# A change to a kernel

A Trainium2 kernel in Tile. Each change is traced through the code before it is run; then its result is given, and at the end why.

## The inputs

From the reference program:

~~~python
D_MODEL = 1024
BATCH = 1
SEQ = 256
DEPTH = 1
HGRN_HEADS = 8
HGRN_DK = D_MODEL // HGRN_HEADS
HGRN_DV = D_MODEL // HGRN_HEADS
HGRN_CHUNK = 64
MOBA_HEADS = 8
MOBA_HD = D_MODEL // MOBA_HEADS
MOBA_BLOCK = 256
MOBA_TOPK = 3
MOBA_QCHUNK = 16
ROPE_THETA = 10000.0
D_FF = ((8 * D_MODEL + 3 * 256 - 1) // (3 * 256)) * 256
N_PROJ = 2 * HGRN_HEADS * HGRN_DK + 2 * HGRN_HEADS * HGRN_DV + 3 * MOBA_HEADS * MOBA_HD + 2 * D_MODEL
DN_ALPHA = (2.0 * DEPTH) ** 0.25
DN_BETA = (8.0 * DEPTH) ** -0.25
LN_EPS = 1e-5
RMS_EPS = 1e-6
kernel_name = 'hybrid_hgrn2_moba_deepnorm'
_drawn_inputs = setup_inputs
def setup_inputs(seed: int = 0) -> dict:
    key = jax.random.key(seed)
    ks = jax.random.split(key, 16)
    def nrm(k, shape, scale):
        return jax.random.normal(k, shape, jnp.float32) * scale
    d_a = HGRN_HEADS * HGRN_DV
    d_b = MOBA_HEADS * MOBA_HD
    return {
        'x': nrm(ks[0], (BATCH, SEQ, D_MODEL), 1.0),
        'w_in': nrm(ks[1], (DEPTH, D_MODEL, N_PROJ), D_MODEL ** -0.5),
        'lb_logits': nrm(ks[2], (DEPTH + 1, HGRN_HEADS * HGRN_DK), 0.1),
        'hgrn_norm_w': 1.0 + nrm(ks[3], (DEPTH, d_a), 0.02),
        'w_branch_a': nrm(ks[4], (DEPTH, d_a, D_MODEL), d_a ** -0.5),
        'w_branch_b': nrm(ks[5], (DEPTH, d_b, D_MODEL), d_b ** -0.5),
        'b_gate': nrm(ks[6], (DEPTH, 2 * D_MODEL), 0.1),
        'w_out': nrm(ks[7], (DEPTH, D_MODEL, D_MODEL), D_MODEL ** -0.5 * DN_BETA),
        'ln1_w': 1.0 + nrm(ks[8], (DEPTH, D_MODEL), 0.02),
        'ln1_b': nrm(ks[9], (DEPTH, D_MODEL), 0.02),
        'w_ffn_in': nrm(ks[10], (DEPTH, D_MODEL, 2 * D_FF), D_MODEL ** -0.5),
        'w_ffn_down': nrm(ks[11], (DEPTH, D_FF, D_MODEL), D_FF ** -0.5 * DN_BETA),
        'ln2_w': 1.0 + nrm(ks[12], (DEPTH, D_MODEL), 0.02),
        'ln2_b': nrm(ks[13], (DEPTH, D_MODEL), 0.02),
    }
def setup_inputs(seed=0):
    import zlib
    import numpy as np
    out = dict(_drawn_inputs(seed))
    spreads = {}
    factors = {'lb_logits': 8.0,
     'hgrn_norm_w': 24.97,
     'b_gate': 7.994,
     'ln1_w': 2.88,
     'ln1_b': 2.726,
     'ln2_w': 24.012,
     'ln2_b': 22.881,
     'w_branch_b': 3.19}
    for name, (base, spread) in spreads.items():
        noise = np.random.default_rng([zlib.crc32(name.encode()), seed]).standard_normal(out[name].shape)
        drawn = base * np.exp(spread * noise) if base else spread * noise
        out[name] = jnp.asarray(drawn.astype(out[name].dtype))
    for name, factor in factors.items():
        out[name] = (out[name] * factor).astype(out[name].dtype)
    return out
~~~

## The kernel

This version passes the check below.

~~~python
import math
from contextlib import ExitStack
import numpy as np
import concourse.bass as bass
import concourse.tile as tile
from concourse import mybir
from concourse._compat import with_exitstack
F32 = mybir.dt.float32
F32R = mybir.dt.float32r
U32 = mybir.dt.uint32
AF = mybir.ActivationFunctionType
ALU = mybir.AluOpType
PSUM = bass.MemoryType.PSUM
P = 128
T = 256
NT = T // P
D = 1024
KC = D // P
H = 8
FF = 2816
NF = FF // P
LEVELS = 7
ALPHA = 2.0 ** 0.25
LN_EPS = 1e-5
RMS_EPS = 1e-6
SCALE = P ** -0.5
NEG = -1e30
LOOKAHEAD = 3
START = (1, 1, 2, 2, 2)
WARM = 12
HOLD_OUT = 0
EARLY = 4
HOLD_IN = 2
HOLD_DOWN = 3
TR1 = 2
C_ID = 0
C_COS = C_ID + P
C_SIN = C_COS + T
C_CAUSAL = C_SIN + T
C_MASK = C_CAUSAL + 3 * P
C_END = C_MASK + LEVELS * P
ORDER = np.concatenate([np.arange(P), np.arange(T - 1, P - 1, -1)])
def shape_constants():
    c = np.zeros((P, C_END), np.float32)
    i = np.arange(P)
    c[:, C_ID:C_ID + P] = np.eye(P, dtype=np.float32)
    c[:, C_CAUSAL:C_CAUSAL + P] = np.where(i[None, :] <= i[:, None], 0.0, NEG)
    c[:, C_CAUSAL + 2 * P:C_MASK] = np.where(i[None, :] >= i[:, None], 0.0, NEG)
    half = P // 2
    inv = np.float32(10000.0) ** (-np.arange(half, dtype=np.float32) / np.float32(half))
    ang = np.arange(T, dtype=np.float32)[:, None] * inv.astype(np.float32)[None, :]
    cos = np.cos(ang.astype(np.float64)).astype(np.float32)[ORDER].T
    sin = np.sin(ang.astype(np.float64)).astype(np.float32)[ORDER].T
    c[:, C_COS:C_COS + T] = np.concatenate([cos, cos], 0)
    c[:, C_SIN:C_SIN + T] = np.concatenate([-sin, sin], 0)
    for l in range(LEVELS):
        n = 2 ** l
        b, r = i >> (l + 1), (i >> l) & 1
        m = (b[:, None, None, None] == np.arange(64 // n)[None, :, None, None]) & \
            (r[:, None, None, None] == np.arange(2)[None, None, :, None]) & np.ones((1, 1, 1, n), bool)
        c[:, C_MASK + l * P:C_MASK + (l + 1) * P] = m.reshape(P, P)
    return c
@with_exitstack
def hybrid_layer_kernel(ctx: ExitStack, tc, x, xT, vecs, w_in, w_branch_a, w_branch_b, w_out, ln1_w, ln1_b,
                        w_ffn_in, w_ffn_down, ln2_w, ln2_b, consts, out):
    nc = tc.nc
    pool = lambda name, bufs, **kw: ctx.enter_context(tc.tile_pool(name=name, bufs=bufs, **kw))
    cp = pool("cp", 1)
    wraw = pool("wraw", 3)
    whi = pool("whi", 4)
    wlo = pool("wlo", 4)
    big = pool("big", 12)
    sm = pool("sm", 2)
    klp = pool("klp", 1)
    mm = pool("mm", 4, space=PSUM)
    aux = pool("aux", 4, space=PSUM)
    def slot(name, dt=F32):
        return big.tile([P, 2048], dt, tag="s8", name=name)
    def r32(ap):
        return ap.bitcast(F32)
    loads = []
    def add(src, held=False):
        loads.append((src, held))
    W = w_in[0]
    def cols(w, c0, n=256):
        return w[:, c0:c0 + n].rearrange("(k p) c -> p k c", p=P)
    def rows(w, k0, kn, c0, n):
        return w[k0 * P:(k0 + kn) * P, c0:c0 + n].rearrange("(k p) c -> p k c", p=P)
    def feat_plan(w, c0, n):
        for c in range(c0, c0 + n, 256):
            add(cols(w, c))
    def tok_plan(w, c0, n):
        for c in range(c0, c0 + n, 512):
            add(rows(w, 0, 4, c, 512))
            add(rows(w, 4, 4, c, 512))
    feat_plan(W, 1024, 1024)
    feat_plan(W, 0, 1024)
    tok_plan(W, 2048, 1024)
    feat_plan(W, 3072, 1024)
    feat_plan(W, 8192, 1024)
    feat_plan(W, 7168, 1024)
    for c in range(2):
        feat_plan(W, 5120 + c * 512, 512)
        feat_plan(W, 4096 + c * 512, 512)
        tok_plan(W, 6144 + c * 512, 512)
    feat_plan(w_branch_a[0], 0, 1024)
    feat_plan(w_branch_b[0], 0, 1024)
    for k in range(0, KC, 2):
        add(rows(w_out[0], k, 2, 0, 1024), k < HOLD_OUT)
    for j in range(0, NF, 2):
        add(cols(w_ffn_in[0], j * P), j < HOLD_IN)
        add(cols(w_ffn_in[0], FF + j * P), j < HOLD_IN)
    for k in range(0, NF, 2):
        add(rows(w_ffn_down[0], k, 2, 0, 1024))
    ready = []
    state = {"next": 0}
    def split(dst_h, dst_l, src):
        nc.scalar.copy(dst_h, src)
        nc.vector.tensor_sub(dst_l, src, r32(dst_h))
    def ks_of(pieces):
        at = np.cumsum((0,) + tuple(pieces))
        return [slice(int(a), int(b)) for a, b in zip(at[:-1], at[1:])]
    def stage(pieces=None, eng=nc.vector):
        i = state["next"]
        if i >= len(loads):
            return
        state["next"] += 1
        src, held = loads[i]
        k = src.shape[1]
        view = lambda z: z.rearrange("p (k c) -> p k c", k=k)
        raw = view(wraw.tile([P, 2048], F32, tag="raw", name=f"raw{i}"))
        if held:
            h, l = view(slot(f"wh{i}", F32R)), view(slot(f"wl{i}", F32R))
        else:
            h = view(whi.tile([P, 2048], F32R, tag="h", name=f"wh{i}"))
            l = view(wlo.tile([P, 2048], F32R, tag="l", name=f"wl{i}"))
        for ks in ks_of(pieces or (k,)):
            nc.sync.dma_start(raw[:, ks, :], src[:, ks, :])
            nc.scalar.copy(h[:, ks, :], raw[:, ks, :])
            yield
            eng.tensor_sub(l[:, ks, :], raw[:, ks, :], r32(h[:, ks, :]))
            yield
        ready.append((h, l))
    def fetch(ahead=LOOKAHEAD):
        while state["next"] < len(loads) and len(ready) < 1 + ahead:
            for _ in stage((4, 4) if 0 < state["next"] < 4 else None):
                pass
            if state["next"] == 4:
                nc.sync.dma_start(cst, consts)
        return ready.pop(0)
    def prefetch(n):
        for _ in range(n):
            for _ in stage():
                pass
    xTr = slot("xTr").rearrange("p (k t) -> p k t", k=KC)
    xTh = slot("xTh", F32R).rearrange("p (k t) -> p k t", k=KC)
    xTl = slot("xTl", F32R).rearrange("p (k t) -> p k t", k=KC)
    idle = cp.tile([P, P], F32, tag="idle", name="idle")
    nc.vector.memset(idle, 0.0)
    warm = aux.tile([P, P], F32, tag="aux", name="warm")
    for _ in range(WARM):
        nc.tensor.matmul(warm, idle, idle, start=True, stop=True)
    act = cp.tile([P, 2], F32, tag="act", name="act")
    nc.vector.memset(act, 0.0)
    nc.scalar.activation(act[:, 0:1], act[:, 1:2], AF.Exp)
    vec = cp.tile([P, 5 * H], F32, tag="vec", name="vec")
    first = stage(START)
    for i, ks in enumerate(ks_of(START)):
        nc.sync.dma_start(xTr[:, ks, :], xT[:, ks, :])
        split(xTh[:, ks, :], xTl[:, ks, :], xTr[:, ks, :])
        next(first)
        next(first)
    list(first)
    nc.sync.dma_start(vec, vecs)
    cst = cp.tile([P, C_END], F32, tag="cst", name="cst")
    ident = cst[:, C_ID:C_ID + P]
    causal = cst[:, C_CAUSAL:C_MASK]
    cos = cst[:, C_COS:C_COS + T]
    sin = cst[:, C_SIN:C_SIN + T]
    masks = cst[:, C_MASK:C_END].bitcast(U32).rearrange("p (l t) -> p l t", l=LEVELS)
    half = cp.tile([P, 4], F32, tag="half", name="half")
    nc.vector.memset(half, -0.5)
    nw = vec[:, 16:24]
    bg = vec[:, 24:40]
    lbm = cp.tile([P, 4 * H], F32, tag="lbm", name="lbm")
    nc.vector.tensor_max(lbm[:, 0:H], vec[:, 0:H], vec[:, H:2 * H])
    nc.vector.tensor_sub(lbm[:, H:2 * H], vec[:, 0:H], lbm[:, 0:H])
    nc.vector.tensor_sub(lbm[:, 2 * H:3 * H], vec[:, H:2 * H], lbm[:, 0:H])
    lbe = cp.tile([P, 4 * H], F32, tag="lbe", name="lbe")
    nc.scalar.activation(lbe[:, 0:2 * H], lbm[:, H:3 * H], AF.Exp)
    nc.vector.tensor_add(lbe[:, 2 * H:3 * H], lbe[:, 0:H], lbe[:, H:2 * H])
    nc.vector.reciprocal(lbe[:, 3 * H:4 * H], lbe[:, 2 * H:3 * H])
    lb = cp.tile([P, 2 * H], F32, tag="lb", name="lb")
    nc.vector.tensor_mul(lb[:, 0:H], lbe[:, 0:H], lbe[:, 3 * H:4 * H])
    nc.vector.tensor_scalar(lb[:, H:2 * H], lb[:, 0:H], -1.0, 1.0, op0=ALU.mult, op1=ALU.add)
    def feat_pair(name, ah=None, al=None):
        ah, al = (xTh, xTl) if ah is None else (ah, al)
        wh, wl = fetch()
        ps = mm.tile([P, 2, T], F32, tag="mm", name=name)
        for f in range(2):
            feat_steps(ps[:, f, :], wh, wl, f, ah, al, range(KC))
        return ps
    def feat_steps(ps, wh, wl, f, ah, al, ks):
        wcol = slice(f * P, (f + 1) * P)
        for k in ks:
            nc.tensor.matmul(ps, wh[:, k, wcol], ah[:, k, :], start=(k == 0), stop=False)
            nc.tensor.matmul(ps, wh[:, k, wcol], al[:, k, :], start=False, stop=False)
            nc.tensor.matmul(ps, wl[:, k, wcol], ah[:, k, :], start=False, stop=(k == KC - 1))
    def feat_first(name):
        wh, wl = fetch()
        pss = [mm.tile([P, T], F32, tag="mm", name=f"{name}{f}") for f in range(2)]
        for k in range(KC):
            for f in range(2):
                feat_steps(pss[f], wh, wl, f, xTh, xTl, (k,))
        return pss
    def tok_chunk(name, evac):
        pss = [mm.tile([P, 512], F32, tag="mm", name=f"{name}_{t}") for t in range(NT)]
        for q in range(2):
            wh, wl = fetch()
            for t in range(NT):
                ts = slice(t * P, (t + 1) * P)
                for k in range(4):
                    kk = 4 * q + k
                    nc.tensor.matmul(pss[t], xTh[:, kk, ts], wh[:, k, :], start=(kk == 0), stop=False)
                    nc.tensor.matmul(pss[t], xTl[:, kk, ts], wh[:, k, :], start=False, stop=False)
                    nc.tensor.matmul(pss[t], xTh[:, kk, ts], wl[:, k, :], start=False, stop=(kk == KC - 1))
            yield
        for t in range(NT):
            evac(t, pss[t])
    halves = lambda z: z.rearrange("p (u h t) -> p u h t", u=NT, h=H)
    Fg, Kt, Qg = halves(slot("Fg")), halves(slot("Kt")), halves(slot("Qg"))
    by_half = lambda ps: ps.rearrange("p (u t) -> p u t", u=NT)
    def forget(h, ps):
        nc.scalar.activation(Kt[:, :, h, :], by_half(ps), AF.Sigmoid, scale=-1.0)
        nc.scalar.activation(Fg[:, :, h, :], by_half(ps), AF.Sigmoid)
        nc.vector.tensor_scalar(Fg[:, :, h, :], Fg[:, :, h, :], lb[:, H + h:H + h + 1], lb[:, h:h + 1],
                                op0=ALU.mult, op1=ALU.add)
    for f, ps in enumerate(feat_first("hf0")):
        forget(f, ps)
    for j in range(1, 4):
        ps = feat_pair(f"hf{j}")
        for f in range(2):
            forget(2 * j + f, ps[:, f, :])
    for j in range(4):
        ps = feat_pair(f"hq{j}")
        sg = sm.tile([P, 2, T], F32, tag="sg", name=f"sgq{j}")
        nc.scalar.activation(sg, ps, AF.Sigmoid)
        for f in range(2):
            h = 2 * j + f
            nc.vector.scalar_tensor_tensor(Qg[:, :, h, :], by_half(ps[:, f, :]), lb[:, H + h:H + h + 1],
                                           by_half(sg[:, f, :]), op0=ALU.mult, op1=ALU.mult)
    hv = slot("hv").rearrange("p (t d) -> p t d", t=NT)
    hgs = slot("hgs").rearrange("p (h t) -> p h t", h=H)
    yah = slot("yah", F32R).rearrange("p (h t) -> p h t", h=H)
    yal = slot("yal", F32R).rearrange("p (h t) -> p h t", h=H)
    def free_view(ap, offset, dims):
        return bass.AP(ap.tensor, ap.offset + offset, [ap.ap[0]] + dims)
    def earlier(z, n, h0=0, nh=H):
        return free_view(z, h0 * P, [[P, nh], [2 * n, 64 // n], [H * P + n, NT], [1, n]])
    def later(z, n, h0=0, nh=H):
        return free_view(z, h0 * P + n, [[P, nh], [2 * n, 64 // n], [H * P - n, NT], [1, n]])
    def hgrn_steps():
        Qt, SD = halves(slot("Qt")), halves(slot("SD"))
        Tt = slot("Tt")
        for g in range(H // 2):
            ps = aux.tile([P, NT, 2, P], F32, tag="aux", name=f"sd{g}")
            for u in range(NT):
                for a in range(2):
                    h = 2 * g + a
                    nc.tensor.matmul(ps[:, u, a, :], Kt[:, u, h, :], Qg[:, u, h, :], start=True, stop=True)
            nc.vector.tensor_tensor(SD[:, :, 2 * g:2 * g + 2, :], ps,
                                    ident[:, None, None, :].to_broadcast([P, NT, 2, P]), op=ALU.mult)
        nc.vector.tensor_mul(Qt, Qg, Fg)
        yield
        tot, size = Fg, NT * H * P
        off = 0
        for l in range(LEVELS):
            n = 2 ** l
            nb = 64 // n
            KL = klp.tile([P, H, P], F32, tag="kl", name=f"kl{l}")
            nc.scalar.copy(KL.rearrange("p h (b u i) -> p h b u i", u=NT, i=n), earlier(Kt, n))
            for g in range(2):
                ps = aux.tile([P, 4, P], F32, tag="aux", name=f"sc{l}_{g}")
                for a in range(4):
                    h = 4 * g + a
                    nc.tensor.matmul(ps[:, a, :], KL[:, h, :], later(Qt, n, h, 1), start=True, stop=True)
                m = masks[:, l, :].rearrange("p (b u i) -> p b u i", u=NT, i=n)
                nc.vector.copy_predicated(later(SD, n, 4 * g, 4),
                                          m[:, None, :, :, :].to_broadcast([P, 4, nb, NT, n]),
                                          ps.rearrange("p a (b u i) -> p a b u i", u=NT, i=n))
            first = free_view(tot, 0, [[2, H * nb], [size // NT + 1, NT], [0, n]])
            second = free_view(tot, 1, [[2, H * nb], [size // NT - 1, NT], [0, n]])
            flat = lambda z: z.rearrange("p h b u i -> p (h b) u i")
            nc.vector.tensor_mul(flat(later(Qt, n)), flat(later(Qt, n)), first)
            nc.vector.tensor_mul(flat(earlier(Kt, n)), flat(earlier(Kt, n)), second)
            if l < LEVELS - 1:
                nxt = Tt[:, off:off + size // 2]
                nc.vector.tensor_mul(nxt, free_view(tot, 0, [[2, size // 2]]), free_view(tot, 1, [[2, size // 2]]))
                off += size // 2
                tot, size = nxt, size // 2
            yield
        SL = klp.tile([P, H, P], F32, tag="kl", name="SL")
        for g in range(2):
            ps = aux.tile([P, 4, P], F32, tag="aux", name=f"sc7_{g}")
            for a in range(4):
                nc.tensor.matmul(ps[:, a, :], Kt[:, 0, 4 * g + a, :], Qt[:, 1, 4 * g + a, :], start=True, stop=True)
            nc.scalar.copy(SL[:, 4 * g:4 * g + 4, :], ps)
        yield
        on = slot("on").rearrange("p (t d) -> p t d", t=NT)
        for g in range(2):
            for u in range(NT):
                ps = aux.tile([P, 4, P], F32, tag="aux", name=f"o{g}{u}")
                for a in range(4):
                    h = 4 * g + a
                    hd = slice(h * P, (h + 1) * P)
                    if u == 1:
                        nc.tensor.matmul(ps[:, a, :], SL[:, h, :], hv[:, 0, hd], start=True, stop=False)
                    nc.tensor.matmul(ps[:, a, :], SD[:, u, h, :], hv[:, u, hd], start=(u == 0), stop=True)
                sq = sm.tile([P, 4, P], F32, tag="sg", name=f"sq{g}{u}")
                nc.scalar.activation(sq, ps, AF.Square)
                st = sm.tile([P, 12], F32, tag="ost", name=f"ost{g}{u}")
                nc.vector.reduce_sum(st[:, 0:4], sq, axis=mybir.AxisListType.X)
                nc.vector.tensor_scalar(st[:, 4:8], st[:, 0:4], 1.0 / P, RMS_EPS, op0=ALU.mult, op1=ALU.add)
                nc.gpsimd.tensor_tensor(st[:, 8:12], st[:, 4:8], half, op=ALU.pow)
                dst = on[:, u, g * 512:(g + 1) * 512].rearrange("p (a d) -> p a d", a=4)
                nc.vector.tensor_tensor(dst, ps, st[:, 8:12, None].to_broadcast([P, 4, P]), op=ALU.mult)
            yield
            for j in range(2):
                h0 = 4 * g + 2 * j
                pt = aux.tile([P, 2, T], F32, tag="aux", name=f"ot{g}{j}")
                for a in range(2):
                    for u in range(NT):
                        hd = slice((h0 + a) * P, (h0 + a + 1) * P)
                        nc.tensor.transpose(pt[:, a, u * P:(u + 1) * P], on[:, u, hd], ident)
                ya = sm.tile([P, 2, T], F32, tag="sg", name=f"ya{g}{j}")
                nc.vector.tensor_mul(ya, pt, hgs[:, h0:h0 + 2, :])
                split(yah[:, h0:h0 + 2, :], yal[:, h0:h0 + 2, :], ya)
        yield
    class Steps:
        def __init__(self):
            self.gens = []
        def step(self, n=1):
            for _ in range(n):
                while self.gens:
                    try:
                        next(self.gens[0])
                        break
                    except StopIteration:
                        self.gens.pop(0)
        def drain(self):
            while self.gens:
                self.step()
    side = Steps()
    side.gens.append(hgrn_steps())
    side.step()
    for c in range(2):
        for _ in tok_chunk(f"hi{c}", lambda t, ps: nc.scalar.copy(hv[:, t, c * 512:(c + 1) * 512], ps)):
            side.step()
    for j in range(4):
        ps = feat_pair(f"hg{j}")
        sg = sm.tile([P, 2, T], F32, tag="sg", name=f"sgg{j}")
        nc.scalar.activation(sg, ps, AF.Sigmoid)
        for f in range(2):
            h = 2 * j + f
            nc.vector.scalar_tensor_tensor(hgs[:, h, :], ps[:, f, :], nw[:, h:h + 1], sg[:, f, :],
                                           op0=ALU.mult, op1=ALU.mult)
        side.step()
    def gates(name, b0):
        g = slot(name).rearrange("p (c t) -> p c t", c=KC)
        for j in range(4):
            ps = feat_pair(f"{name}{j}")
            for f in range(2):
                c = 2 * j + f
                nc.scalar.activation(g[:, c, :], ps[:, f, :], AF.Sigmoid, bias=bg[:, b0 + c:b0 + c + 1])
            side.step()
        return g
    gb = gates("gb", KC)
    ga = gates("ga", 0)
    side.drain()
    qT = slot("qT").rearrange("p (h t) -> p h t", h=H)
    kT = slot("kT").rearrange("p (h t) -> p h t", h=H)
    mv = slot("mv").rearrange("p (t d) -> p t d", t=NT)
    ybh = slot("ybh", F32R).rearrange("p (h t) -> p h t", h=H)
    ybl = slot("ybl", F32R).rearrange("p (h t) -> p h t", h=H)
    def rope_pair(nm, dst, j):
        ps = feat_pair(f"m{nm}{j}")
        hs = slice(2 * j, 2 * j + 2)
        bc = lambda z: z[:, None, :].to_broadcast([P, 2, T])
        tmp = sm.tile([P, 2, T], F32, tag="sg", name=f"rt{nm}{j}")
        nc.scalar.copy(tmp[0:64], ps[64:P])
        nc.scalar.copy(tmp[64:P], ps[0:64])
        nc.vector.tensor_mul(dst[:, hs, :], ps, bc(cos))
        nc.gpsimd.tensor_mul(tmp, tmp, bc(sin))
        nc.gpsimd.tensor_add(dst[:, hs, :], dst[:, hs, :], tmp)
    def moba_head(h):
        ps = aux.tile([P, 3 * P], F32, tag="aux", name=f"s{h}")
        nc.tensor.matmul(ps[:, 0:P], qT[:, h, 0:P], kT[:, h, 0:P], start=True, stop=True)
        nc.tensor.matmul(ps[:, P:3 * P], qT[:, h, P:T], kT[:, h, :], start=True, stop=True)
        s = sm.tile([P, 3 * P], F32, tag="ms", name=f"ms{h}")
        st = sm.tile([P, 8], F32, tag="st", name=f"st{h}")
        nc.vector.tensor_tensor(s, ps, causal, op=ALU.add)
        nc.vector.reduce_max(st[:, 0:1], s[:, 0:P], axis=mybir.AxisListType.X)
        nc.vector.reduce_max(st[:, 1:2], s[:, P:3 * P], axis=mybir.AxisListType.X)
        nc.vector.tensor_scalar(st[:, 2:4], st[:, 0:2], -SCALE, None, op0=ALU.mult)
        p = s
        nc.scalar.activation(p[:, 0:P], s[:, 0:P], AF.Exp, bias=st[:, 2:3], scale=SCALE, accum_out=st[:, 4:5])
        nc.scalar.activation(p[:, P:3 * P], s[:, P:3 * P], AF.Exp, bias=st[:, 3:4], scale=SCALE, accum_out=st[:, 5:6])
        nc.vector.reciprocal(st[:, 6:8], st[:, 4:6])
        nc.vector.tensor_scalar(p[:, 0:P], p[:, 0:P], st[:, 6:7], None, op0=ALU.mult)
        nc.vector.tensor_scalar(p[:, P:3 * P], p[:, P:3 * P], st[:, 7:8], None, op0=ALU.mult)
        yield
        pt = aux.tile([P, 3 * P], F32, tag="aux", name=f"pt{h}")
        for b in range(3):
            nc.tensor.transpose(pt[:, b * P:(b + 1) * P], p[:, b * P:(b + 1) * P], ident)
        pT = sm.tile([P, 3 * P], F32, tag="pT", name=f"pT{h}")
        nc.scalar.copy(pT, pt)
        hd = slice(h * P, (h + 1) * P)
        po = aux.tile([P, T], F32, tag="aux", name=f"po{h}")
        nc.tensor.matmul(po, mv[:, 0, hd], pT[:, 0:T], start=True, stop=False)
        nc.tensor.matmul(po[:, P:T], mv[:, 1, hd], pT[:, 2 * P:3 * P], start=False, stop=True)
        split(ybh[:, h, :], ybl[:, h, :], po)
        yield
    def moba_heads(h0):
        heads = [moba_head(h) for h in range(h0, h0 + 4)]
        next(heads[0])
        for i in range(4):
            if i < 3:
                next(heads[i + 1])
            next(heads[i])
            yield
    for c in range(2):
        for j in range(2 * c, 2 * c + 2):
            rope_pair("k", kT, j)
            side.step()
        for j in range(2 * c, 2 * c + 2):
            rope_pair("q", qT, j)
            side.step()
        for _ in tok_chunk(f"mv{c}", lambda t, ps: nc.scalar.copy(mv[:, t, c * 512:(c + 1) * 512], ps)):
            side.step()
        side.gens.append(moba_heads(4 * c))
    for j in range(4):
        side.step()
        ps = feat_pair(f"za{j}", yah, yal)
        cs = slice(2 * j, 2 * j + 2)
        nc.vector.tensor_mul(ga[:, cs, :], ps, ga[:, cs, :])
    side.drain()
    mTh = slot("mTh", F32R).rearrange("p (k t) -> p k t", k=KC)
    mTl = slot("mTl", F32R).rearrange("p (k t) -> p k t", k=KC)
    for j in range(4):
        ps = feat_pair(f"zb{j}", ybh, ybl)
        cs = slice(2 * j, 2 * j + 2)
        nc.vector.tensor_mul(gb[:, cs, :], ps, gb[:, cs, :])
        nc.vector.tensor_add(ga[:, cs, :], ga[:, cs, :], gb[:, cs, :])
        split(mTh[:, cs, :], mTl[:, cs, :], ga[:, cs, :])
    def bcast(name, w, b):
        t = slot(name).rearrange("p (a d) -> p a d", a=2)
        nc.gpsimd.dma_start(t[:, 0, :], w[0].partition_broadcast(P))
        nc.gpsimd.dma_start(t[:, 1, :], b[0].partition_broadcast(P))
        return t
    def rows_pass(parts, lhs, t, tiles, ktot):
        ts = slice(t * P, (t + 1) * P)
        lh, ll = lhs
        for ps, n0 in parts:
            ns = slice(n0, n0 + ps.shape[1])
            for k0, wh, wl in tiles:
                for k in range(2):
                    kk = k0 + k
                    nc.tensor.matmul(ps, lh(kk)[:, ts], wh[:, k, ns], start=(kk == 0), stop=False)
                    nc.tensor.matmul(ps, lh(kk)[:, ts], wl[:, k, ns], start=False, stop=False)
                    nc.tensor.matmul(ps, ll(kk)[:, ts], wh[:, k, ns], start=False, stop=(kk == ktot - 1))
    def layer_norm(name, t, parts, res, wb, r):
        stats = sm.tile([P, len(parts), 6], F32, tag="bst", name=f"{name}s{t}")
        for i, (ps, n0) in enumerate(parts):
            ns = slice(n0, n0 + ps.shape[1])
            nc.vector.scalar_tensor_tensor(r[:, ns], res[:, ns], ALPHA, ps, op0=ALU.mult, op1=ALU.add)
            nc.vector.bn_stats(stats[:, i, :], r[:, ns])
        ag = sm.tile([P, 4], F32, tag="bag", name=f"{name}a{t}")
        nc.vector.bn_aggr(ag[:, 0:2], stats)
        nc.vector.tensor_scalar(ag[:, 2:3], ag[:, 1:2], LN_EPS, None, op0=ALU.add)
        nc.gpsimd.tensor_tensor(ag[:, 3:4], ag[:, 2:3], half[:, 0:1], op=ALU.pow)
        n = D // 2
        for i in range(2):
            ns = slice(i * n, (i + 1) * n)
            nc.vector.scalar_tensor_tensor(r[:, ns], r[:, ns], ag[:, 0:1], wb[:, 0, ns],
                                           op0=ALU.subtract, op1=ALU.mult)
        for i in range(2):
            ns = slice(i * n, (i + 1) * n)
            nc.vector.scalar_tensor_tensor(r[:, ns], r[:, ns], ag[:, 3:4], wb[:, 1, ns],
                                           op0=ALU.mult, op1=ALU.add)
    def row_parts(name, widths, n0=0):
        parts = []
        for i, (p, w) in enumerate(widths):
            parts.append((p.tile([P, w], F32, tag="aux" if p is aux else "mm", name=f"{name}{i}"), n0))
            n0 += w
        return parts
    xr = slot("xr").rearrange("p (t d) -> p t d", t=NT)
    nc.gpsimd.dma_start(xr, x.rearrange("(t p) d -> p t d", p=P))
    wb1 = bcast("wb1", ln1_w, ln1_b)
    x1 = slot("x1").rearrange("p (t d) -> p t d", t=NT)
    x1h = slot("x1h", F32R).rearrange("p (k t) -> p k t", k=KC)
    x1l = slot("x1l", F32R).rearrange("p (k t) -> p k t", k=KC)
    ah = [slot(f"ah{i}", F32R).rearrange("p (k t) -> p k t", k=KC) for i in range(3)]
    al = [slot(f"al{i}", F32R).rearrange("p (k t) -> p k t", k=KC) for i in range(3)]
    def norm1(t):
        layer_norm("n1", t, pss[t], xr[:, t, :], wb1, x1[:, t, :])
    def norm1_transpose(t):
        ts = slice(t * P, (t + 1) * P)
        for g in range(2):
            ps = mm.tile([P, 4, P], F32, tag="mm", name=f"x1t{t}{g}")
            for a in range(4):
                k = 4 * g + a
                nc.tensor.transpose(ps[:, a, :], x1[:, t, k * P:(k + 1) * P], ident)
            ks = slice(4 * g, 4 * g + 4)
            split(x1h[:, ks, ts], x1l[:, ks, ts], ps)
    class FfnEarly:
        def __init__(self, t, j, wg, wu):
            self.t, self.j, self.wg, self.wu = t, j, wg, wu
            self.ts = slice(t * P, (t + 1) * P)
            self.ps = mm.tile([P, 2, 256], F32, tag="mm", name=f"fe{j}{t}")
        def product(self, i, w):
            (wh, wl), ps, ts = w, self.ps[:, i, :], self.ts
            for k in range(KC):
                nc.tensor.matmul(ps, x1h[:, k, ts], wh[:, k, :], start=(k == 0), stop=False)
                nc.tensor.matmul(ps, x1l[:, k, ts], wh[:, k, :], start=False, stop=False)
                nc.tensor.matmul(ps, x1h[:, k, ts], wl[:, k, :], start=False, stop=(k == KC - 1))
        def gate(self):
            self.product(0, self.wg)
        def up(self):
            self.product(1, self.wu)
        def silu(self):
            self.sg = sm.tile([P, 256], F32, tag="sg", name=f"se{self.j}{self.t}")
            nc.scalar.activation(self.sg, self.ps[:, 0, :], AF.Silu)
            nc.vector.tensor_mul(self.sg, self.sg, self.ps[:, 1, :])
        def transpose(self):
            pt = aux.tile([P, 2, P], F32, tag="aux", name=f"fet{self.j}{self.t}")
            for a in range(2):
                nc.tensor.transpose(pt[:, a, :], self.sg[:, a * P:(a + 1) * P], ident)
            js = slice(self.j, self.j + 2)
            split(ah[0][:, js, self.ts], al[0][:, js, self.ts], pt)
    ET = mybir.EngineType
    lhs = (lambda kk: mTh[:, kk, :], lambda kk: mTl[:, kk, :])
    pss = [row_parts(f"wo{t}", [(aux, 512)] * 2) for t in range(NT)]
    wb2 = bcast("wb2", ln2_w, ln2_b)
    with tc.manual_schedule(engines={ET.PE, ET.DVE, ET.Activation}):
        tiles = [(2 * q,) + fetch(0) for q in range(4)]
        for q in range(4):
            rows_pass(pss[0], lhs, 0, tiles[q:q + 1], KC)
        prefetch(2)
        norm1(0)
        for q in range(4):
            if q == 3:
                norm1_transpose(0)
            rows_pass(pss[1], lhs, 1, tiles[q:q + 1], KC)
            if q < 2:
                prefetch(1)
        early = [ready.pop(0) for _ in range(4)]
        e = [[FfnEarly(t, 2 * i, *early[2 * i:2 * i + 2]) for i in range(2)] for t in range(NT)]
        e[0][0].gate()
        e[0][0].up()
        norm1(1)
        e[0][0].silu()
        e[0][1].gate()
        norm1_transpose(1)
        prefetch(2)
        e[0][1].up()
        e[0][1].silu()
        e[1][0].gate()
        e[1][0].up()
        e[0][0].transpose()
        e[0][1].transpose()
        e[1][0].silu()
        e[1][1].gate()
        e[1][1].up()
        e[1][0].transpose()
    e[1][1].silu()
    e[1][1].transpose()
    for j in range(EARLY, NF, 2):
        pg = feat_pair(f"fg{j}", x1h, x1l)
        pu = feat_pair(f"fu{j}", x1h, x1l)
        sg = sm.tile([P, 2, T], F32, tag="sg", name=f"sf{j}")
        nc.scalar.activation(sg, pg, AF.Silu)
        nc.vector.tensor_mul(sg, sg, pu)
        i, k = divmod(j, KC)
        split(ah[i][:, k:k + 2, :], al[i][:, k:k + 2, :], sg)
    pss = [row_parts("wd0", [(aux, 512)] * 2), row_parts("wd1", [(aux, 512), (aux, 256), (mm, 256)])]
    lhs = (lambda kk: ah[kk // KC][:, kk % KC, :], lambda kk: al[kk // KC][:, kk % KC, :])
    y = slot("y").rearrange("p (t d) -> p t d", t=NT)
    tiles = []
    for q in range(NF // 2):
        tiles.append((2 * q,) + fetch())
        rows_pass(pss[0], lhs, 0, tiles[-1:], NF)
        if q < NF // 2 - HOLD_DOWN:
            rows_pass(pss[1], lhs, 1, tiles[-1:], NF)
    layer_norm("n2", 0, pss[0], x1[:, 0, :], wb2, y[:, 0, :])
    nc.sync.dma_start(out[0:P, :], y[:, 0, :])
    with tc.manual_schedule(engines={mybir.EngineType.PE}):
        rows_pass(pss[1], lhs, 1, tiles[-HOLD_DOWN:], NF)
    layer_norm("n2", 1, pss[1], x1[:, 1, :], wb2, y[:, 1, :])
    nc.sync.dma_start(out[P:T, 0:512], y[:, 1, 0:512])
    nc.scalar.dma_start(out[P:T, 512:D], y[:, 1, 512:D])
_INS = ['x', 'xT', 'vecs', 'w_in', 'w_branch_a', 'w_branch_b', 'w_out', 'ln1_w', 'ln1_b', 'w_ffn_in', 'w_ffn_down',
        'ln2_w', 'ln2_b', 'consts']
def kernel(**inputs):
    import concourse.bacc as _bacc
    from concourse.bass_utils import run_bass_kernel_spmd as _run
    given = {name: np.asarray(a) for name, a in inputs.items()}
    x = given['x'][0][ORDER]
    given['x'] = x
    given['xT'] = x.T.reshape(KC, P, T).transpose(1, 0, 2)
    given['vecs'] = np.concatenate([given[n].reshape(-1, P) for n in ('lb_logits', 'hgrn_norm_w', 'b_gate')]).T
    given['consts'] = shape_constants()
    nc = _bacc.Bacc("TRN2", target_bir_lowering=False, num_devices=1)
    arrays, args = {}, []
    for name in _INS:
        a = np.ascontiguousarray(given[name])
        arrays[f"in_{name}_dram"] = a
        args.append(nc.dram_tensor(f"in_{name}_dram", a.shape, mybir.dt.from_np(a.dtype), kind="ExternalInput").ap())
    args.append(nc.dram_tensor("out_0_dram", (T, D), F32, kind="ExternalOutput").ap())
    with tile.TileContext(nc, schedule_with_timeline_sim=True) as tc:
        hybrid_layer_kernel(tc, *args)
    r = _run(nc, [arrays], core_ids=[0])
    got = np.empty((1, T, D), np.float32)
    got[0, ORDER] = r.results[0]["out_0_dram"]
    return got
~~~

## The check

Each version is built for the chip and then run in the instruction-level simulator with its race detector on. The run must end, and the outputs must be finite and agree with the reference within bounds. A version can fail by a data race, a semaphore race, a deadlock, NaN or inf, wrong values, a read of memory that it has not written, or a refusal by the build. The simulator fills memory that was never written with NaN and refuses most reads of bytes that still belong to an earlier tile. Tile gives a tile its slot at its first write; tiles of one tag take their slots in the order in which the code first writes them, while other ready work may be reordered; a deadlock over slots is found when the kernel is built. The race detector takes semaphore waits and drains, with what follows from them, as order. Queue order serves between TensorE's matmuls and transposes, except in the row-tile case below; on another engine it does not order a compute instruction's write after an earlier compute instruction's read, whatever the distance. It also counts as data races, when nothing orders them, two engines on one PSUM bank and 32-partition quadrant, reads included; two matmuls from different row tiles of one tiling mode into one bank and quadrant; and two Pool instructions in which different Q7 cores both read or both write the same 16 partitions, the cores being counted from each operand's start partition. A wait on an engine's compute instruction covers its earlier compute instructions. Most reads of SBUF or PSUM bytes last written under another tensor's name are refused, padding included.

## Change 1, to the kernel above

~~~diff
--- before.py
+++ after.py
@@ -26,8 +26,8 @@
 SCALE = P ** -0.5
 NEG = -1e30
 LOOKAHEAD = 3
-START = (1, 1, 2, 2, 2)
-WARM = 12
+START = ((1, 1, 2, 2, 2), (4, 4), (4, 4), (8,))
+WARM = 7
 HOLD_OUT = 0
 EARLY = 4
 HOLD_IN = 2
@@ -143,35 +143,15 @@
         ready.append((h, l))
     def fetch(ahead=LOOKAHEAD):
         while state["next"] < len(loads) and len(ready) < 1 + ahead:
-            for _ in stage((4, 4) if 0 < state["next"] < 4 else None):
-                pass
-            if state["next"] == 4:
-                nc.sync.dma_start(cst, consts)
+            list(stage())
         return ready.pop(0)
     def prefetch(n):
         for _ in range(n):
-            for _ in stage():
-                pass
+            list(stage())
     xTr = slot("xTr").rearrange("p (k t) -> p k t", k=KC)
     xTh = slot("xTh", F32R).rearrange("p (k t) -> p k t", k=KC)
     xTl = slot("xTl", F32R).rearrange("p (k t) -> p k t", k=KC)
-    idle = cp.tile([P, P], F32, tag="idle", name="idle")
-    nc.vector.memset(idle, 0.0)
-    warm = aux.tile([P, P], F32, tag="aux", name="warm")
-    for _ in range(WARM):
-        nc.tensor.matmul(warm, idle, idle, start=True, stop=True)
-    act = cp.tile([P, 2], F32, tag="act", name="act")
-    nc.vector.memset(act, 0.0)
-    nc.scalar.activation(act[:, 0:1], act[:, 1:2], AF.Exp)
     vec = cp.tile([P, 5 * H], F32, tag="vec", name="vec")
-    first = stage(START)
-    for i, ks in enumerate(ks_of(START)):
-        nc.sync.dma_start(xTr[:, ks, :], xT[:, ks, :])
-        split(xTh[:, ks, :], xTl[:, ks, :], xTr[:, ks, :])
-        next(first)
-        next(first)
-    list(first)
-    nc.sync.dma_start(vec, vecs)
     cst = cp.tile([P, C_END], F32, tag="cst", name="cst")
     ident = cst[:, C_ID:C_ID + P]
     causal = cst[:, C_CAUSAL:C_MASK]
@@ -179,20 +159,20 @@
     sin = cst[:, C_SIN:C_SIN + T]
     masks = cst[:, C_MASK:C_END].bitcast(U32).rearrange("p (l t) -> p l t", l=LEVELS)
     half = cp.tile([P, 4], F32, tag="half", name="half")
-    nc.vector.memset(half, -0.5)
     nw = vec[:, 16:24]
     bg = vec[:, 24:40]
-    lbm = cp.tile([P, 4 * H], F32, tag="lbm", name="lbm")
-    nc.vector.tensor_max(lbm[:, 0:H], vec[:, 0:H], vec[:, H:2 * H])
-    nc.vector.tensor_sub(lbm[:, H:2 * H], vec[:, 0:H], lbm[:, 0:H])
-    nc.vector.tensor_sub(lbm[:, 2 * H:3 * H], vec[:, H:2 * H], lbm[:, 0:H])
-    lbe = cp.tile([P, 4 * H], F32, tag="lbe", name="lbe")
-    nc.scalar.activation(lbe[:, 0:2 * H], lbm[:, H:3 * H], AF.Exp)
-    nc.vector.tensor_add(lbe[:, 2 * H:3 * H], lbe[:, 0:H], lbe[:, H:2 * H])
-    nc.vector.reciprocal(lbe[:, 3 * H:4 * H], lbe[:, 2 * H:3 * H])
     lb = cp.tile([P, 2 * H], F32, tag="lb", name="lb")
-    nc.vector.tensor_mul(lb[:, 0:H], lbe[:, 0:H], lbe[:, 3 * H:4 * H])
-    nc.vector.tensor_scalar(lb[:, H:2 * H], lb[:, 0:H], -1.0, 1.0, op0=ALU.mult, op1=ALU.add)
+    def lower_bounds():
+        lbm = cp.tile([P, 4 * H], F32, tag="lbm", name="lbm")
+        nc.vector.tensor_max(lbm[:, 0:H], vec[:, 0:H], vec[:, H:2 * H])
+        nc.vector.tensor_sub(lbm[:, H:2 * H], vec[:, 0:H], lbm[:, 0:H])
+        nc.vector.tensor_sub(lbm[:, 2 * H:3 * H], vec[:, H:2 * H], lbm[:, 0:H])
+        lbe = cp.tile([P, 4 * H], F32, tag="lbe", name="lbe")
+        nc.scalar.activation(lbe[:, 0:2 * H], lbm[:, H:3 * H], AF.Exp)
+        nc.vector.tensor_add(lbe[:, 2 * H:3 * H], lbe[:, 0:H], lbe[:, H:2 * H])
+        nc.vector.reciprocal(lbe[:, 3 * H:4 * H], lbe[:, 2 * H:3 * H])
+        nc.vector.tensor_mul(lb[:, 0:H], lbe[:, 0:H], lbe[:, 3 * H:4 * H])
+        nc.vector.tensor_scalar(lb[:, H:2 * H], lb[:, 0:H], -1.0, 1.0, op0=ALU.mult, op1=ALU.add)
     def feat_pair(name, ah=None, al=None):
         ah, al = (xTh, xTl) if ah is None else (ah, al)
         wh, wl = fetch()
@@ -206,9 +186,9 @@
             nc.tensor.matmul(ps, wh[:, k, wcol], ah[:, k, :], start=(k == 0), stop=False)
             nc.tensor.matmul(ps, wh[:, k, wcol], al[:, k, :], start=False, stop=False)
             nc.tensor.matmul(ps, wl[:, k, wcol], ah[:, k, :], start=False, stop=(k == KC - 1))
-    def feat_first(name):
-        wh, wl = fetch()
-        pss = [mm.tile([P, T], F32, tag="mm", name=f"{name}{f}") for f in range(2)]
+    def feat_first(name, pool, tag):
+        wh, wl = fetch(0)
+        pss = [pool.tile([P, T], F32, tag=tag, name=f"{name}{f}") for f in range(2)]
         for k in range(KC):
             for f in range(2):
                 feat_steps(pss[f], wh, wl, f, xTh, xTl, (k,))
@@ -235,10 +215,39 @@
         nc.scalar.activation(Fg[:, :, h, :], by_half(ps), AF.Sigmoid)
         nc.vector.tensor_scalar(Fg[:, :, h, :], Fg[:, :, h, :], lb[:, H + h:H + h + 1], lb[:, h:h + 1],
                                 op0=ALU.mult, op1=ALU.add)
-    for f, ps in enumerate(feat_first("hf0")):
-        forget(f, ps)
-    for j in range(1, 4):
+    ET = mybir.EngineType
+    with tc.manual_schedule(engines={ET.PE, ET.DVE, ET.Activation}):
+        act = cp.tile([P, 2], F32, tag="act", name="act")
+        nc.vector.memset(act, 0.0)
+        nc.scalar.activation(act[:, 0:1], act[:, 1:2], AF.Exp)
+        idle = cp.tile([P, P], F32, tag="idle", name="idle")
+        nc.vector.memset(idle, 0.0)
+        warm = aux.tile([P, P], F32, tag="aux", name="warm")
+        for _ in range(WARM):
+            nc.tensor.matmul(warm, idle, idle, start=True, stop=True)
+        nc.vector.memset(half, -0.5)
+        w0 = stage(START[0])
+        for ks in ks_of(START[0]):
+            nc.sync.dma_start(xTr[:, ks, :], xT[:, ks, :])
+            split(xTh[:, ks, :], xTl[:, ks, :], xTr[:, ks, :])
+            next(w0)
+            next(w0)
+        list(w0)
+        list(stage(START[1]))
+        nc.sync.dma_start(vec, vecs)
+        hf0 = feat_first("hf0", aux, "aux")
+        list(stage(START[2]))
+        lower_bounds()
+        hf1 = feat_first("hf1", mm, "mm")
+        list(stage(START[3]))
+        for f in range(2):
+            forget(f, hf0[f])
+    for f in range(2):
+        forget(2 + f, hf1[f])
+    for j in range(2, 4):
         ps = feat_pair(f"hf{j}")
+        if j == 2:
+            tc.keep_in_program_order(nc.sync.dma_start(cst, consts))
         for f in range(2):
             forget(2 * j + f, ps[:, f, :])
     for j in range(4):
@@ -468,7 +477,7 @@
                     nc.tensor.matmul(ps, lh(kk)[:, ts], wh[:, k, ns], start=(kk == 0), stop=False)
                     nc.tensor.matmul(ps, lh(kk)[:, ts], wl[:, k, ns], start=False, stop=False)
                     nc.tensor.matmul(ps, ll(kk)[:, ts], wh[:, k, ns], start=False, stop=(kk == ktot - 1))
-    def layer_norm(name, t, parts, res, wb, r):
+    def layer_norm(name, t, parts, res, wb, r, shares=((nc.vector, 512), (nc.vector, 512)), store=None):
         stats = sm.tile([P, len(parts), 6], F32, tag="bst", name=f"{name}s{t}")
         for i, (ps, n0) in enumerate(parts):
             ns = slice(n0, n0 + ps.shape[1])
@@ -478,15 +487,14 @@
         nc.vector.bn_aggr(ag[:, 0:2], stats)
         nc.vector.tensor_scalar(ag[:, 2:3], ag[:, 1:2], LN_EPS, None, op0=ALU.add)
         nc.gpsimd.tensor_tensor(ag[:, 3:4], ag[:, 2:3], half[:, 0:1], op=ALU.pow)
-        n = D // 2
-        for i in range(2):
-            ns = slice(i * n, (i + 1) * n)
-            nc.vector.scalar_tensor_tensor(r[:, ns], r[:, ns], ag[:, 0:1], wb[:, 0, ns],
-                                           op0=ALU.subtract, op1=ALU.mult)
-        for i in range(2):
-            ns = slice(i * n, (i + 1) * n)
-            nc.vector.scalar_tensor_tensor(r[:, ns], r[:, ns], ag[:, 3:4], wb[:, 1, ns],
-                                           op0=ALU.mult, op1=ALU.add)
+        edges = np.cumsum([0] + [n for _, n in shares])
+        shares = [(eng, slice(int(a), int(a) + n)) for (eng, n), a in zip(shares, edges)]
+        for eng, ns in shares:
+            eng.scalar_tensor_tensor(r[:, ns], r[:, ns], ag[:, 0:1], wb[:, 0, ns], op0=ALU.subtract, op1=ALU.mult)
+        for eng, ns in shares:
+            eng.scalar_tensor_tensor(r[:, ns], r[:, ns], ag[:, 3:4], wb[:, 1, ns], op0=ALU.mult, op1=ALU.add)
+            if store is not None:
+                nc.sync.dma_start(store[:, ns], r[:, ns])
     def row_parts(name, widths, n0=0):
         parts = []
         for i, (p, w) in enumerate(widths):
@@ -537,7 +545,6 @@
                 nc.tensor.transpose(pt[:, a, :], self.sg[:, a * P:(a + 1) * P], ident)
             js = slice(self.j, self.j + 2)
             split(ah[0][:, js, self.ts], al[0][:, js, self.ts], pt)
-    ET = mybir.EngineType
     lhs = (lambda kk: mTh[:, kk, :], lambda kk: mTl[:, kk, :])
     pss = [row_parts(f"wo{t}", [(aux, 512)] * 2) for t in range(NT)]
     wb2 = bcast("wb2", ln2_w, ln2_b)
@@ -595,9 +602,8 @@
     nc.sync.dma_start(out[0:P, :], y[:, 0, :])
     with tc.manual_schedule(engines={mybir.EngineType.PE}):
         rows_pass(pss[1], lhs, 1, tiles[-HOLD_DOWN:], NF)
-    layer_norm("n2", 1, pss[1], x1[:, 1, :], wb2, y[:, 1, :])
-    nc.sync.dma_start(out[P:T, 0:512], y[:, 1, 0:512])
-    nc.scalar.dma_start(out[P:T, 512:D], y[:, 1, 512:D])
+    layer_norm("n2", 1, pss[1], x1[:, 1, :], wb2, y[:, 1, :],
+               shares=((nc.vector, 352), (nc.vector, 352), (nc.gpsimd, 320)), store=out[P:T, :])
 _INS = ['x', 'xT', 'vecs', 'w_in', 'w_branch_a', 'w_branch_b', 'w_out', 'ln1_w', 'ln1_b', 'w_ffn_in', 'w_ffn_down',
         'ln2_w', 'ln2_b', 'consts']
 def kernel(**inputs):
~~~

### Trace

1. The diff, hunk by hunk.
- Constants: `START` becomes four piece lists, one for each of loads 0 to 3; `WARM` drops from 12 to 7.
- `fetch`/`prefetch`: the `(4, 4)` pieces and the `cst` DMA leave `fetch`. The warm-up, the `xT` load and the `vecs` DMA leave this place.
- The `half` memset moves; the `lbm`/`lbe`/`lb` code is wrapped in `lower_bounds()`.
- `feat_first` takes a pool and tag and calls `fetch(0)`.
- A new `manual_schedule` block on PE, DVE and ACT holds the warm-up, four `stage` calls, `hf0` (tag `aux`), `hf1` (tag `mm`), `lower_bounds()` and two `forget` calls. The `cst` DMA follows `feat_pair("hf2")`, wrapped in `tc.keep_in_program_order`.
- `layer_norm` gains `shares` and `store`; engine and column ranges become parameters.
- `ET` is defined earlier.
- The last `layer_norm` splits columns 352, 352, 320 over DVE, DVE, GpSimd, and stores each share by a DMA from the sync queue.

2. Does every consumer still get the right load? `stage(START[0])` takes load 0 in pieces 0:1, 1:2, 2:4, 4:6, 6:8. Each piece yields twice and the loop calls `next(w0)` twice for each, ten in all; `list(w0)` then runs `ready.append`. `stage(START[1])` appends load 1, so `ready` = [0, 1]. `fetch(0)` tests `len(ready) < 1`, false, and pops load 0 for `hf0`. After `START[2]`, `ready` = [1, 2] and `hf1` pops load 1. After `START[3]`, `ready` = [2, 3] and `state["next"]` = 4. `feat_pair("hf2")` stages loads 4 and 5 to reach four entries and pops load 2; `hf3` stages 6 and pops 3. Loads 0 to 3 are `cols(W, 1024)` through `cols(W, 1792)`, giving heads 0-1, 2-3, 4-5, 6-7, which matches `forget(f, ...)`, `forget(2 + f, ...)` and `forget(2 * j + f, ...)`.

3. Do the weight slots deadlock under the fixed order? `whi` and `wlo` have 4 slots, and the block stages four loads, so none waits there. `wraw` has 3: raw3 needs the slot of raw0, whose last reader is the `tensor_sub` of piece 6:8, earlier in program order. After the block, wh4 needs the slot of wh0, released by the `hf0` matmuls; wh5 needs wh1, released by the `hf1` matmuls. Neither set depends on loads 4 or 5. No cycle forms.

4. PSUM slots at the start. `aux`: `warm`, `hf00`, `hf01` take 3 of 4 banks. `mm`: `hf10`, `hf11` take 2, `hf2` a third, `hf3` the fourth; `hq0` waits for `forget(2, hf1[0])`, which needs only `lb` and the `hf1` matmuls. Each `[P, 256]` fp32 tile is 1 KiB padded to its own bank, so the two interleaved accumulation groups of `feat_first` each have a bank, and `start=(k == 0)` of one does not clear the bits of the other.

5. Who writes the moved data before the first read?
- `vec`: `nc.sync.dma_start(vec, vecs)` precedes `lower_bounds()`.
- `lb`: written in `lower_bounds()`, before the first `forget`.
- `half`: memset in the block; first read in `hgrn_steps`.
- `xTh`, `xTl`: all eight k slices are split before `hf0`.
- `cst`: its DMA is traced at j = 2; the first reader is `ident` in `hgrn_steps`, reached at `side.step()` after the `hq` loop.
- `big` slots: `Fg` and `Kt` are created before the block and first written in `forget(0, ...)`, after `xTr`, `xTh`, `xTl`; five of 12 slots.
All are closed by program order, from which Tile draws its waits. The implementation of `tc.keep_in_program_order` is not printed; the verdict does not rest on it.

6. `layer_norm` with default shares. `edges` = [0, 512, 1024]; `zip` pairs two shares with 0 and 512, giving slices 0:512 and 512:1024 on DVE, both passes in the old order. `store` is None for `n1` and for `n2` at t = 0, so those instructions are unchanged.

7. The last call. `edges` = [0, 352, 704, 1024]; slices 0:352, 352:704, 704:1024 cover all 1024 columns once. `store[:, ns]` is `out[128:256, ns]`, each DMA traced after the second pass on the same `r[:, ns]`, and the three destinations are disjoint. `ag[:, 0:1]` comes from `bn_aggr` on DVE and `ag[:, 3:4]` from the GpSimd `pow`; both are tracked reads.

8. Is memory legal for the GpSimd share? `r` is `y[:, 1, :]`, `wb` is `wb2`, `ag` is an `sm` tile: all SBUF. The PSUM reads of `ps` stay in the first loop on `nc.vector`, so the rule that GpSimd cannot touch PSUM holds.

9. Neighbours on the Pool engine. The order is the `pow` writing `ag[:, 3:4]`, then pass one on 704:1024, then pass two, which reads `r[:, 704:1024]` and `ag[:, 3:4]`. All operands start at partition 0 and span 128, so each Q7 core touches its own 16 partitions in all three instructions, and the cross-core condition of the race detector is not met. Contention with DVE on the shared port pair blocks one instruction for a time and does not alter data.

10. Is the instruction itself legal on GpSimd? The new lines reduce to `nc.gpsimd.scalar_tensor_tensor(r[:, ns], r[:, ns], ag[:, 0:1], wb[:, 0, ns], op0=ALU.subtract, op1=ALU.mult)`: two tensor streams, one pointer scalar and two chained ALU operations. The Trainium skill ("VectorE: DVE Perf Modes") treats `scalar_tensor_tensor` as a Vector instruction, among those whose start partitions the compiler back end compares. The Trainium skill ("GPSIMD Engine Reference") describes Pool opcodes as entries in a table of Q7 software kernels, and names `tensor_tensor`, `tensor_reduce`, `iota`, `memset`, `tensor_copy` and DMAs; `scalar_tensor_tensor` is not among them. Every use of it in the earlier kernel is on `nc.vector`, and GpSimd there computes only two-input `tensor_tensor` forms. The Trainium skill does not say outright that Pool lacks the opcode, so the question has no closing line: nothing printed supports the instruction on that engine, and the kernel is built for the chip before it is simulated.

11. Weighing. The reordering at the start keeps load order, slot counts and first writes sound (steps 2 to 5), and the column split is arithmetically complete and free of races (steps 6 to 9). The one open item is the fused two-operation instruction issued on GpSimd. If the engine has no such opcode, the refusal comes at build time on every schedule, ahead of any simulated fault. If the builder accepts it, the values equal those of the DVE form and the version passes. The forecast is a refusal by the build, with a pass as the second most likely result.

Verdict before the run: the build refuses it (chance of passing: 36 in 100).

### Result

The version was refused by the build.

~~~text
ValueError: I-4914: Engine Pool is invalid for TensorScalarPtr instruction. Must be DVE. A scalar_tensor_tensor runs only on the Vector engine (DVE), and the compiler refuses the program. Use nc.vector.scalar_tensor_tensor
  line 626, in kernel: hybrid_layer_kernel(tc, *args)
  line 605, in hybrid_layer_kernel: layer_norm("n2", 1, pss[1], x1[:, 1, :], wb2, y[:, 1, :],
  line 493, in layer_norm: eng.scalar_tensor_tensor(r[:, ns], r[:, ns], ag[:, 0:1], wb[:, 0, ns], op0=ALU.subtract, op1=ALU.mult)
~~~

## Trying a fix

Step 10 found it: `eng.scalar_tensor_tensor` with `nc.gpsimd` from the 320 share is the TensorScalarPtr instruction that I-4914 refuses on Pool, at line 493 through line 605. The second-pass line repeats the slip. A repair must compute that share on GpSimd with two-input `tensor_tensor` forms.

~~~diff
--- before.py
+++ after.py
@@ -478,5 +478,9 @@
                     nc.tensor.matmul(ps, lh(kk)[:, ts], wl[:, k, ns], start=False, stop=False)
                     nc.tensor.matmul(ps, ll(kk)[:, ts], wh[:, k, ns], start=False, stop=(kk == ktot - 1))
-    def layer_norm(name, t, parts, res, wb, r, shares=((nc.vector, 512), (nc.vector, 512)), store=None):
+    def pool_stt(dst, src, s, v, op0, op1):
+        nc.gpsimd.tensor_tensor(dst, src, s.to_broadcast([P, src.shape[1]]), op=op0)
+        nc.gpsimd.tensor_tensor(dst, dst, v, op=op1)
+    dve_stt = nc.vector.scalar_tensor_tensor
+    def layer_norm(name, t, parts, res, wb, r, shares=((dve_stt, 512), (dve_stt, 512)), store=None):
         stats = sm.tile([P, len(parts), 6], F32, tag="bst", name=f"{name}s{t}")
         for i, (ps, n0) in enumerate(parts):
@@ -491,7 +495,7 @@
         shares = [(eng, slice(int(a), int(a) + n)) for (eng, n), a in zip(shares, edges)]
         for eng, ns in shares:
-            eng.scalar_tensor_tensor(r[:, ns], r[:, ns], ag[:, 0:1], wb[:, 0, ns], op0=ALU.subtract, op1=ALU.mult)
+            eng(r[:, ns], r[:, ns], ag[:, 0:1], wb[:, 0, ns], op0=ALU.subtract, op1=ALU.mult)
         for eng, ns in shares:
-            eng.scalar_tensor_tensor(r[:, ns], r[:, ns], ag[:, 3:4], wb[:, 1, ns], op0=ALU.mult, op1=ALU.add)
+            eng(r[:, ns], r[:, ns], ag[:, 3:4], wb[:, 1, ns], op0=ALU.mult, op1=ALU.add)
             if store is not None:
                 nc.sync.dma_start(store[:, ns], r[:, ns])
@@ -604,5 +608,5 @@
         rows_pass(pss[1], lhs, 1, tiles[-HOLD_DOWN:], NF)
     layer_norm("n2", 1, pss[1], x1[:, 1, :], wb2, y[:, 1, :],
-               shares=((nc.vector, 352), (nc.vector, 352), (nc.gpsimd, 320)), store=out[P:T, :])
+               shares=((dve_stt, 352), (dve_stt, 352), (pool_stt, 320)), store=out[P:T, :])
 _INS = ['x', 'xT', 'vecs', 'w_in', 'w_branch_a', 'w_branch_b', 'w_out', 'ln1_w', 'ln1_b', 'w_ffn_in', 'w_ffn_down',
         'ln2_w', 'ln2_b', 'consts']
~~~

GpSimd now receives four `tensor_tensor` instructions on columns 704:1024, in the same operation order, while both 352 shares stay fused on DVE. No tile is added, and every Pool operand starts at partition 0, so each core keeps its partitions. The remaining risks are the stride-zero view of an `ag` column, subtract on Pool, and a scheduling fault in the opening block, which the refusal during tracing could have hidden. A pass is expected. Chance of passing: 85 in 100.

The patched version passed the check.

The run confirms that GpSimd accepts two `tensor_tensor` instructions in place of each fused call, stride-zero view included, and that the reordered start passes with it; the version was not run on a chip. The patch cures the fault and keeps the 352, 352, 320 split and its three stores. It gives up fusion on GpSimd, with four instructions where the change had two. No printed call needs the same mending, and no hunk was tested alone. The two-input forms are not the only repair, as "must" above has it: giving the 320 share to `nc.vector` would also meet the message, but would undo the split between the engines.

## Why change 1 failed

An engine that takes an instruction's operands need not have the instruction: `scalar_tensor_tensor` exists on the Vector engine alone. That rule comes from the builder's message, not from operand placement, since `y`, `wb2` and `ag` are all in SBUF. Before the change both normalising passes named `nc.vector` in their own lines, so no caller could move them.

On a chip. The build refuses this version, so no program exists and nothing reaches a chip.

The trace in hindsight. Step 10 decided it, naming the right instruction and engine. It reached this by inference; the message states the rule outright.

Step 2 holds on recounting: from [2, 3], `fetch` stages loads 4 and 5 to reach four entries, and after load 2 is popped `ready` = [3, 4, 5], so `hf3` stages load 6.

The refused version was never simulated. The patched version keeps the start as steps 2 to 5 describe it, `tc.keep_in_program_order` included, and its pass agrees with them. Step 9 counted three Pool instructions. The patched version issues five, the `pow` and four `tensor_tensor`, all starting at partition 0, so its argument carries over.

To carry over. When a change makes the engine a parameter or hands part of an elementwise pass to another engine, substitute each engine passed and check that the instruction itself exists there, as well as its operands' memory. On GpSimd the arithmetic of each of these two passes can be written as two `tensor_tensor` instructions.
